# Intra-chunk score matmuls of the HGRN2 heads split into 64-column tiles, with the matching score gather and PSUM preparation

A Trainium2 kernel in raw Bass, reviewed for correctness before it was run.

## The reference

~~~python
import jax, jax.numpy as jnp
from jax import lax
import numpy as np
D_MODEL = 2048
BATCH = 1
SEQ = 256
DEPTH = 1
CHUNK = 64
EPS = 1e-6
ATTN_HEADS = 16
ATTN_KV_HEADS = 2
ATTN_HEAD_DIM = 64
ATTN_GROUP = ATTN_HEADS // ATTN_KV_HEADS
ATTN_WIDTH = ATTN_HEADS * ATTN_HEAD_DIM
ATTN_KV_WIDTH = ATTN_KV_HEADS * ATTN_HEAD_DIM
WINDOW = 128
WINDOW_CHUNKS = WINDOW // CHUNK
HG_WIDTH = D_MODEL - ATTN_WIDTH
HG_EXPAND = 128
HG_HEADS = HG_WIDTH // HG_EXPAND
HG_KEY_DIM = HG_EXPAND
HG_VAL_DIM = HG_WIDTH // HG_HEADS
HG_KEY_WIDTH = HG_HEADS * HG_KEY_DIM
D_MIX = ATTN_WIDTH + HG_WIDTH
D_FF = 5632
CONV_WIDTH = 3
SPLIT_SIZES = (ATTN_WIDTH, ATTN_KV_WIDTH, ATTN_KV_WIDTH, HG_KEY_WIDTH, HG_KEY_WIDTH, HG_WIDTH, HG_WIDTH)
SPLIT_POINTS = tuple(int(s) for s in np.cumsum(SPLIT_SIZES)[:-1])
D_IN_PROJ = int(sum(SPLIT_SIZES))
kernel_name = "hybrid_swa_hgrn2_convffn"
def rms_norm(x, gain):
    xf = x.astype(jnp.float32)
    y = xf * lax.rsqrt(jnp.mean(xf * xf, axis=-1, keepdims=True) + EPS)
    return (y * gain.astype(jnp.float32)).astype(x.dtype)
def alibi_slopes(n_heads):
    return jnp.asarray(np.array([2.0 ** (-8.0 * (h + 1) / n_heads) for h in range(n_heads)], dtype=np.float32))
def sliding_window_attention(q, k, v, q_gain, k_gain, sinks):
    B, S = q.shape[0], q.shape[1]
    nc = S // CHUNK
    qc = rms_norm(q.reshape(B, nc, CHUNK, ATTN_KV_HEADS, ATTN_GROUP, ATTN_HEAD_DIM), q_gain)
    kc = rms_norm(k.reshape(B, nc, CHUNK, ATTN_KV_HEADS, ATTN_HEAD_DIM), k_gain)
    vc = v.reshape(B, nc, CHUNK, ATTN_KV_HEADS, ATTN_HEAD_DIM)
    def band(t):
        tp = jnp.pad(t, ((0, 0), (WINDOW_CHUNKS - 1, 0), (0, 0), (0, 0), (0, 0)))
        return jnp.concatenate([tp[:, j:j + nc] for j in range(WINDOW_CHUNKS)], axis=2)
    kb, vb = band(kc), band(vc)
    scores = jnp.einsum('bnqhgd,bnkhd->bnhgqk', qc, kb).astype(jnp.float32) * (ATTN_HEAD_DIM ** -0.5)
    chunk_idx = jnp.arange(nc)
    q_pos = chunk_idx[:, None] * CHUNK + jnp.arange(CHUNK)[None, :]
    k_pos = (chunk_idx[:, None] - (WINDOW_CHUNKS - 1)) * CHUNK + jnp.arange(WINDOW)[None, :]
    dist = jnp.abs(q_pos[:, :, None] - k_pos[:, None, :]).astype(jnp.float32)
    valid = k_pos >= 0
    slopes = alibi_slopes(ATTN_HEADS).reshape(ATTN_KV_HEADS, ATTN_GROUP)
    scores = scores - slopes[None, None, :, :, None, None] * dist[None, :, None, None, :, :]
    scores = jnp.where(valid[None, :, None, None, None, :], scores, -1e30)
    sink = jnp.broadcast_to(sinks.astype(jnp.float32).reshape(1, 1, ATTN_KV_HEADS, ATTN_GROUP, 1, 1),
                            scores.shape[:-1] + (1,))
    probs = jax.nn.softmax(jnp.concatenate([scores, sink], axis=-1), axis=-1)[..., :-1]
    out = jnp.einsum('bnhgqk,bnkhd->bnqhgd', probs.astype(vb.dtype), vb)
    return out.reshape(B, S, ATTN_WIDTH)
def hgrn2(q, f, i, g, lower_bound, norm_gain):
    B, S = q.shape[0], q.shape[1]
    nc = S // CHUNK
    out_dtype = q.dtype
    qf = jax.nn.silu(q.astype(jnp.float32))
    forget = lower_bound + (1.0 - lower_bound) * jax.nn.sigmoid(f.astype(jnp.float32))
    kf = 1.0 - forget
    log_f = jnp.log(forget)
    def to_chunks(t, d):
        return t.reshape(B, nc, CHUNK, HG_HEADS, d).transpose(1, 0, 3, 2, 4)
    xs = (to_chunks(qf, HG_KEY_DIM), to_chunks(kf, HG_KEY_DIM),
          to_chunks(log_f, HG_KEY_DIM), to_chunks(i.astype(jnp.float32), HG_VAL_DIM))
    causal = jnp.tril(jnp.ones((CHUNK, CHUNK), dtype=bool))
    def step(state, inp):
        q_c, k_c, lf_c, v_c = inp
        b = jnp.cumsum(lf_c, axis=-2)
        rel = b[..., :, None, :] - b[..., None, :, :]
        decay = jnp.exp(jnp.where(causal[:, :, None], rel, -jnp.inf))
        scores = jnp.einsum('bhtd,bhsd,bhtsd->bhts', q_c, k_c, decay)
        intra = jnp.einsum('bhts,bhsv->bhtv', scores, v_c)
        inter = jnp.einsum('bhtd,bhdv->bhtv', q_c * jnp.exp(b), state)
        b_last = b[..., -1:, :]
        new_state = (jnp.exp(b_last)[..., 0, :, None] * state
                     + jnp.einsum('bhsd,bhsv->bhdv', k_c * jnp.exp(b_last - b), v_c))
        return new_state, intra + inter
    state0 = jnp.zeros((B, HG_HEADS, HG_KEY_DIM, HG_VAL_DIM), jnp.float32)
    _, ys = lax.scan(step, state0, xs)
    o = ys.transpose(1, 0, 3, 2, 4).reshape(B, S, HG_HEADS, HG_VAL_DIM)
    o = rms_norm(o, norm_gain)
    o = o * jax.nn.silu(g.astype(jnp.float32)).reshape(B, S, HG_HEADS, HG_VAL_DIM)
    return o.reshape(B, S, HG_WIDTH).astype(out_dtype)
def conv_ffn(h, w_up, conv_w, conv_b, w_down):
    S = h.shape[1]
    u = h @ w_up
    up = jnp.pad(u, ((0, 0), (CONV_WIDTH - 1, 0), (0, 0)))
    u = sum(conv_w[j] * up[:, j:j + S] for j in range(CONV_WIDTH)) + conv_b
    a, b = jnp.split(u, 2, axis=-1)
    return (jax.nn.silu(a) * b) @ w_down
def setup_inputs(seed: int = 0) -> dict:
    key = jax.random.key(seed)
    ks = jax.random.split(key, 16)
    nrm = jax.random.normal
    return {
        "x": nrm(ks[0], (BATCH, SEQ, D_MODEL), jnp.float32),
        "attn_norm": 1.0 + 0.02 * nrm(ks[1], (DEPTH, D_MODEL), jnp.float32),
        "w_in": nrm(ks[2], (DEPTH, D_MODEL, D_IN_PROJ), jnp.float32) * D_MODEL ** -0.5,
        "q_norm": 1.0 + 0.02 * nrm(ks[3], (DEPTH, ATTN_HEAD_DIM), jnp.float32),
        "k_norm": 1.0 + 0.02 * nrm(ks[4], (DEPTH, ATTN_HEAD_DIM), jnp.float32),
        "attn_sinks": 0.5 * nrm(ks[5], (DEPTH, ATTN_HEADS), jnp.float32),
        "hg_lb_logits": 0.5 * nrm(ks[6], (DEPTH + 1, HG_KEY_WIDTH), jnp.float32),
        "hg_norm": 1.0 + 0.02 * nrm(ks[7], (DEPTH, HG_VAL_DIM), jnp.float32),
        "w_out": nrm(ks[8], (DEPTH, D_MIX, D_MODEL), jnp.float32) * D_MIX ** -0.5,
        "ffn_norm": 1.0 + 0.02 * nrm(ks[9], (DEPTH, D_MODEL), jnp.float32),
        "w_ffn_up": nrm(ks[10], (DEPTH, D_MODEL, 2 * D_FF), jnp.float32) * D_MODEL ** -0.5,
        "ffn_conv_w": nrm(ks[11], (DEPTH, CONV_WIDTH, 2 * D_FF), jnp.float32) * CONV_WIDTH ** -0.5,
        "ffn_conv_b": 0.01 * nrm(ks[12], (DEPTH, 2 * D_FF), jnp.float32),
        "w_ffn_down": nrm(ks[13], (DEPTH, D_FF, D_MODEL), jnp.float32) * D_FF ** -0.5,
    }
def reference(x, attn_norm, w_in, q_norm, k_norm, attn_sinks, hg_lb_logits, hg_norm, w_out,
              ffn_norm, w_ffn_up, ffn_conv_w, ffn_conv_b, w_ffn_down):
    lower_bounds = jnp.cumsum(jax.nn.softmax(hg_lb_logits.astype(jnp.float32), axis=0), axis=0)
    for l in range(DEPTH):
        h = rms_norm(x, attn_norm[l])
        p = h @ w_in[l]
        aq, ak, av, hq, hf, hi, hg = jnp.split(p, SPLIT_POINTS, axis=-1)
        attn_out = sliding_window_attention(aq, ak, av, q_norm[l], k_norm[l], attn_sinks[l])
        hg_out = hgrn2(hq, hf, hi, hg, lower_bounds[l], hg_norm[l])
        mix = jnp.concatenate([attn_out, hg_out], axis=-1)
        x = x + mix @ w_out[l]
        h = rms_norm(x, ffn_norm[l])
        x = x + conv_ffn(h, w_ffn_up[l], ffn_conv_w[l], ffn_conv_b[l], w_ffn_down[l])
    return x
_drawn_inputs = setup_inputs
def setup_inputs(seed=0):
    import zlib
    import numpy as np
    out = dict(_drawn_inputs(seed))
    spreads = {}
    factors = {'attn_norm': 3.967,
     'q_norm': 8.0,
     'k_norm': 8.0,
     'attn_sinks': 8.0,
     'hg_norm': 6.236,
     'ffn_norm': 11.593,
     'ffn_conv_b': 24.499}
    for name, (base, spread) in spreads.items():
        noise = np.random.default_rng([zlib.crc32(name.encode()), seed]).standard_normal(out[name].shape)
        drawn = base * np.exp(spread * noise) if base else spread * noise
        out[name] = __import__('jax').numpy.asarray(drawn.astype(out[name].dtype))
    for name, factor in factors.items():
        out[name] = (out[name] * factor).astype(out[name].dtype)
    return out
~~~

## The kernel before

This version passed the check below.

Parts that the change does not touch are left out, as marked.

~~~python
import concourse.bass as bass
from concourse import mybir
from contextlib import ExitStack
F32 = mybir.dt.float32
F32R = mybir.dt.float32r
I32 = mybir.dt.int32
ACT = mybir.ActivationFunctionType
ALU = mybir.AluOpType
AX = mybir.AxisListType.X
P = 128
D_MODEL, SEQ, CHUNK = 2048, 256, 64
EPS = 1e-6
HEADS, KV_HEADS, HEAD_DIM = 16, 2, 64
HG_HEADS, HG_DIM = 8, 128
D_FF, CONV = 5632, 3
KT = D_MODEL // P
KT_FF = D_FF // P
TT = SEQ // P
RING = 4
FREE = 1
BANK_PAIRS = 2
GC = 256
GT = 512
Q_GROUPS = HEADS * HEAD_DIM // GC
PAIRS = HG_HEADS // 2
COL_Q, COL_KV = 0, HEADS * HEAD_DIM
COL_HQ = COL_KV + 2 * KV_HEADS * HEAD_DIM
COL_HF = COL_HQ + HG_HEADS * HG_DIM
COL_HI = COL_HF + HG_HEADS * HG_DIM
COL_HG = COL_HI + HG_HEADS * HG_DIM
BLOCK = 4
LEVELS = [4, 8, 16, 32, 64]
MASKED_LEVELS = LEVELS[:-1]
NL = len(LEVELS)
HALF = P // 2
UP_GROUPS = D_FF // GC
OUT_GROUPS = D_MODEL // GT
NORM_ROUNDS = [(0, 0), (1, 0), (0, 1), (1, 1), (2, 0), (2, 1), (3, 0), (3, 1)]
NORM_ROUNDS_OF_UNIT = [3, 4, 6, 8]
Q_F0 = 1 + Q_GROUPS
QUADS_OUT = KT // 8
Q_OUT = Q_F0 + 4 * PAIRS
Q_UP = Q_OUT + QUADS_OUT * OUT_GROUPS
Q_DOWN = Q_UP + 2 * UP_GROUPS
DOWN_UNITS = KT_FF // 2
G_OUT = 0
G_UP = G_OUT + OUT_GROUPS
G_DOWN = G_UP + 2 * UP_GROUPS
KEYS = P + (SEQ - CHUNK)
FAR = -1e34
EXP_MAX = 2.0 ** 62
FORGET_MIN = 2.0 ** -63
def hybrid_layer(nc, x, attn_norm, w_in, q_norm, k_norm, sinks, lb_logits, hg_norm, w_out,
                 ffn_norm, w_up, conv_w, conv_b, w_down, out):
    ctx = ExitStack()
    with ctx:
        def sb(name, shape, dt=F32):
            return ctx.enter_context(nc.sbuf_tensor(name, shape, dt))
        def sem(name):
            return ctx.enter_context(nc.semaphore(name))
        xt = sb("xt", [P, TT, D_MODEL])
        hs = sb("hs", [P, KT, 2 * SEQ], F32R)
        raw = sb("raw", [P, RING, 1024])
        w_hi = sb("w_hi", [P, RING, 1024], F32R)
        w_lo = sb("w_lo", [P, RING, 1024], F32R)
        ident = sb("ident", [P, P])
        head_mean = sb("head_mean", [P, P])
        all_mean = sb("all_mean", [P, P])
        slopes = sb("slopes", [P, HEADS])
        sink = sb("sink", [P, HEADS])
        eps = sb("eps", [P, 1])
        rows = sb("rows", [P, 1 + 1 + CONV, P])
        N_SMALL = 2 * HG_HEADS + 3 + 2 * KT
        N_CONV = 2 * D_FF // P
# ... lines 75 to 82 left out
        K_GAIN = 2 * HG_HEADS + 1
        HG_GAIN = 2 * HG_HEADS + 2
        X_GAIN = [2 * HG_HEADS + 3, 2 * HG_HEADS + 3 + KT]
        C_BIAS = N_SMALL
# ... lines 87 to 101 left out
        place = list(small)
        level_mask = sb_at(place, "level_mask", [P, NL - 1, TT, HALF])
        block_mask = sb_at(place, "block_mask", [P, TT, P])
        tile_start = sb_at(place, "tile_start", [P, 2 * SEQ])
        dist = sb_at(place, "dist", [P, KEYS])
        place = list(small)
        U = sb_at(place, "U", [P, 2, SEQ + 2])
        C = sb_at(place, "C", [P, 2, 2, SEQ])
# ... lines 110 to 112 left out
        FE = sb_at(place, "FE", [P, 2, SEQ])
        setup_place = list(place)
        QE = sb_at(place, "QE", [P, 2, SEQ])
        GE = sb_at(place, "GE", [P, 2, SEQ])
        IE = sb_at(place, "IE", [P, 2, SEQ])
        V = sb_at(place, "V", [P, 2, TT, P])
        SG = sb_at(place, "SG", [P, 2 * SEQ])
        SQ = sb_at(place, "SQ", [P, 2 * SEQ])
        RS = sb_at(place, "RS", [P, 2 * SEQ])
        ST = sb_at(place, "ST", [P, 2, 3, P])
        shared = list(place)
        K = sb_at(place, "K", [P, 2, SEQ])
        LF = sb_at(place, "LF", [P, 2 * SEQ])
        B = sb_at(place, "B", [P, 2 * SEQ])
        XK = sb_at(place, "XK", [P, NL, 2 * SEQ])
        attention_place = list(place)
        QB = sb_at(place, "QB", [P, 2 * SEQ])
        KB = sb_at(place, "KB", [P, 2 * SEQ])
        twice_centre = sb_at(place, "twice_centre", [P, 2 * SEQ // BLOCK])
        E = sb_at(place, "E", [P, NL + 1, 2, 2 * SEQ // 2])
        place = list(setup_place)
        SM = sb_at(place, "SM", [P, 8, P])
        mask_work = sb_at(place, "mask_work", [P, NL, P])
        place = list(attention_place)
        kz = sb_at(place, "kz", [P, KV_HEADS * 2, SEQ])
        vt = sb_at(place, "vt", [P, 3, P])
        QN = sb_at(place, "QN", [P, 2, SEQ])
        PR = sb_at(place, "PR", [P, 4, KEYS])
# ... lines 141 to 143 left out
        PT = sb_at(place, "PT", [P, 2, 2, 2, 2, P])
# ... lines 145 to 151 left out
        bank = [ctx.enter_context(nc.psum_tensor(f"bank{i}", [P, 512], F32)) for i in range(8)]
# ... lines 153 to 214 left out
        CROSS, WITHIN = slice(P, 2 * P), 2 * P
        def level_columns(l):
            return l // 4, (l % 4) * P
        def halves(ap, width):
# ... lines 219 to 274 left out
        def _(pool):
# ... lines 276 to 299 left out
            pool.wait_ge(x_transposed, 2 * KT // 4)
            pool.memset(XK[:, :, :], 0.0).then_inc(xk_cleared, 1)
        @block.scalar
        def _(act):
# ... lines 304 to 318 left out
            def h_hi_round(which, k, t, n, out_b):
                act.wait_ge(x_transposed, n + 1)
                for i in range(4):
                    col = X_GAIN[which] + 4 * k + i
                    last = act.activation(hs[:, 4 * k + i, t * P:(t + 1) * P], out_b[:, i * P:(i + 1) * P],
                                          ACT.Identity, scale=cols[:, col:col + 1])
                last.then_inc(h_hi, 1)
            for t in range(TT):
                act.wait_ge(x_loaded[t], 16)
# ... lines 328 to 347 left out
            act.wait_ge(units_used, 2 * RING)
            act.activation(SQ[:, 0:SEQ], bank[0][:, 0:SEQ], ACT.Square).then_inc(att_squared, 1)
            act.copy(FE[:, 1, :], bank[0][:, SEQ:2 * SEQ]).then_inc(v_copied, 1)
            make_hi(2, 0)
            att_rms(0, SEQ)
# ... lines 353 to 381 left out
            def attention(g, quad):
                act.wait_ge(units_used, (quad + 1) * RING)
                act.activation(SQ[:, :], bank[(quad - 1) % 2][:, :], ACT.Square).then_inc(att_squared, 1)
                if g:
                    copy_pt(g - 1, 0)
# ... lines 387 to 434 left out
            def i_slot(j, quad):
# ... lines 436 to 442 left out
                act.activation(KB[:, :], QB[:, :], ACT.Exp, scale=-0.5)
                act.activation(QB[:, :], QB[:, :], ACT.Exp, scale=0.5).then_inc(decays_made, 1)
                sigmoid_rest(j * 3 + 1)
                for i in range(1, RING):
# ... lines 447 to 456 left out
            def f_slot_of_next(j, quad):
# ... lines 458 to 470 left out
                act.copy(mix[:, bass.ds(j * 2 + KT // 2, 2), 0:SEQ],
                         RS[:, :].rearrange("p (a t) -> p a t", a=2)).then_inc(hg_hi, 1)
            q_slot(0, Q_F0 + 1, attention_ends=True)
            with act.Fori(0, PAIRS - 1) as j:
                i_slot(j, j * 4 + Q_F0 + 2)
# ... lines 476 to 481 left out
            def second_norm(n):
                act.wait_ge(groups_evacuated, G_OUT + n + 1 + BANK_PAIRS)
                c = slice(n * GT, (n + 1) * GT)
                for t in range(TT):
                    act.activation(squares[:, t, c], xt[:, t, c], ACT.Square,
                                   accum_out=ss_part[:, t, n:n + 1]).then_inc(x_squared, 1)
                for t in range(TT):
                    h_hi_round(1, n, t, (KT // 4 + n) * TT + t, bank[4 + t])
            for i in range(RING):
                make_hi(Q_OUT + 2, i)
# ... lines 492 to 507 left out
            act.wait_ge(row_spread, 1)
            act.activation(x_rms_row[:, :], bank[6][:, 0:SEQ], ACT.Identity, scale=float(HG_DIM))\
                .then_inc(row_made, 1)
            make_hi(Q_UP + 1, 3)
# ... lines 512 to 545 left out
            for n in range(OUT_GROUPS):
                for u in range(n * DOWN_UNITS, (n + 1) * DOWN_UNITS):
                    if u >= 2 * RING:
                        make_hi(Q_DOWN + u // RING, u % RING)
                    if n and u == n * DOWN_UNITS + 2 * RING:
                        store(n - 1)
            c = slice((OUT_GROUPS - 1) * GT, OUT_GROUPS * GT)
            for t in range(TT):
                act.wait_ge(last_added, t + 1)
                act.dma_start(out_v[:, t, c], xt[:, t, c]).then_inc(stored, 16)
            act.wait_ge(stored, 16 * (OUT_GROUPS - 1 + TT))
        @block.vector
        def _(dve):
            def make_lo(quad, i):
                dve.wait_ge(units_hi, quad * RING + i + 1)
                dve.tensor_tensor(w_lo[:, i, :], raw[:, i, :], w_hi[:, i, :].bitcast(F32), ALU.subtract)\
                    .then_inc(units_split, 1)
            def evacuate(group, n, units, dst):
                dve.wait_ge(units_used, units + RING)
                b0, b1 = pair_of(group)
                dve.tensor_reduce(dst[:, 0, :], b0[:, :].rearrange("p (h t) -> p t h", h=2), AX, ALU.add)
                dve.tensor_reduce(dst[:, 1, :], b1[:, :].rearrange("p (h t) -> p t h", h=2), AX, ALU.add)\
                    .then_inc(u_summed, 1)
                dve.wait_ge(u_summed, n + 1)
                dve.tensor_tensor(dst, dst, x_rms_row[:, :].rearrange("p (c t) -> p c t", c=1)
                                  .broadcast_to([P, 2, SEQ]), ALU.mult).then_inc(groups_evacuated, 1)
            def h_lo_round(which, k, t, n, out_b):
                dve.wait_ge(h_hi, n + 1)
                for i in range(4):
                    col = X_GAIN[which] + 4 * k + i
                    tokens = slice(t * P, (t + 1) * P)
                    last = dve.scalar_tensor_tensor(hs[:, 4 * k + i, SEQ + t * P:SEQ + (t + 1) * P],
                                                    out_b[:, i * P:(i + 1) * P], cols[:, col:col + 1],
                                                    hs[:, 4 * k + i, tokens].bitcast(F32),
                                                    ALU.mult, ALU.subtract)
                last.then_inc(h_lo, 1)
            dve.memset(head_mean[:, :], 0.0).then_inc(mask_step, 1)
            dve.wait_ge(mask_step, 1)
            for h in range(2):
                s = slice(h * HEAD_DIM, (h + 1) * HEAD_DIM)
                dve.memset(head_mean[s, s], 1.0 / HEAD_DIM)
            for t in range(TT):
                dve.wait_ge(x_rs, t + 1)
                for k in range(KT // 4):
                    c = slice(k * GT, (k + 1) * GT)
                    dve.tensor_scalar(squares[:, t, c], xt[:, t, c], ss[:, t:t + 1], None, ALU.mult)\
                        .then_inc(x_scaled, 1)
                if t == 0:
                    dve.wait_ge(rows_transposed, 1)
                    dve.tensor_copy(cols[:, 0:N_SMALL], bank[3][:, 0:N_SMALL]).then_inc(cols_made, 1)
            dve.wait_ge(cols_made, 1)
            for n, (k, t) in enumerate(NORM_ROUNDS):
                h_lo_round(0, k, t, n, bank[4 + n % 4])
                if n + 1 in NORM_ROUNDS_OF_UNIT:
                    make_lo(0, NORM_ROUNDS_OF_UNIT.index(n + 1))
            make_lo(1, 0)
            dve.wait_ge(rows_transposed, 2)
            dve.tensor_copy(cols[:, N_SMALL:], bank[3][:, N_SMALL:N_SMALL + (1 + CONV) * N_CONV])\
                .then_inc(cols_made, 1)
            l0, l1 = cols[:, 0:HG_HEADS], cols[:, HG_HEADS:2 * HG_HEADS]
            dve.tensor_scalar(q_gain[:, :], cols[:, 2 * HG_HEADS:2 * HG_HEADS + 1], HEAD_DIM ** -0.5,
                              None, ALU.mult)
            dve.tensor_tensor(lb_t[:, 0, :], l0, l1, ALU.max).then_inc(param_step, 1)
            dve.wait_ge(param_step, 1)
            dve.tensor_tensor(lb_t[:, 1, :], l0, lb_t[:, 0, :], ALU.subtract)
            dve.tensor_tensor(lb_t[:, 2, :], l1, lb_t[:, 0, :], ALU.subtract).then_inc(param_step, 1)
            dve.wait_ge(param_exp, 1)
            dve.tensor_tensor(lb_t[:, 3, :], lb_t[:, 1, :], lb_t[:, 2, :], ALU.add).then_inc(param_step, 1)
            dve.wait_ge(param_step, 3)
            dve.reciprocal(lb_t[:, 0, :], lb_t[:, 3, :]).then_inc(param_step, 1)
            dve.wait_ge(param_step, 4)
            dve.tensor_tensor(lb[:, :], lb_t[:, 1, :], lb_t[:, 0, :], ALU.mult).then_inc(param_step, 1)
            dve.wait_ge(param_step, 5)
# ... lines 619 to 624 left out
            dve.tensor_tensor(ints[:, 3, :], ints[:, 0, :], ints[:, 1, :], ALU.bitwise_xor)\
                .then_inc(mask_step, 1)
            apart = ints[:, 5:8, :].rearrange("p a b -> p (a b)")[:, 0:KEYS]
            dve.scalar_tensor_tensor(dist[:, :], apart, -1.0, apart, ALU.mult, ALU.min)\
                .then_inc(mask_step, 1)
# ... lines 630 to 633 left out
            for l, w in enumerate(MASKED_LEVELS):
                dve.tensor_scalar(mask_work[:, l, :], SM[:, 0, :], float(w), None, ALU.is_ge)
            dve.tensor_scalar(mask_work[:, NL - 1, :], ints[:, 2, :], 0.0, None, ALU.is_ge).then_inc(mask_step, 1)
            dve.wait_ge(mask_step, 5)
            for l, w in enumerate(MASKED_LEVELS):
                dve.scalar_tensor_tensor(mask_work[:, l, :], SM[:, 0, :], 2.0 * w,
                                         mask_work[:, l, :], ALU.is_lt, ALU.mult)
            for t in range(TT):
                dve.scalar_tensor_tensor(block_mask[:, t, :], SM[:, 0, :], float(BLOCK),
                                         mask_work[:, NL - 1, :], ALU.is_lt, ALU.mult)
            first, second = slice(0, CHUNK), slice(CHUNK, P)
            dve.memset(dist[first, CHUNK:P], FAR)
            dve.memset(dist[first, P + 2 * CHUNK:P + 3 * CHUNK], FAR)
            dve.memset(dist[second, P:P + CHUNK], FAR).then_inc(mask_step, 1)
            dve.wait_ge(mask_step, 6)
            for l, w in enumerate(MASKED_LEVELS):
                _, work_right = halves(mask_work[:, l, :], w)
                _, before_right = halves(SM[:, 4, :], w)
                for t in range(TT):
                    last = dve.tensor_tensor(level_mask[:, l, t, :].rearrange("p (n w) -> p n w", w=w),
                                             work_right, before_right, ALU.mult)
            last.then_inc(masks_made, 1)
            for half in range(2):
                dve.memset(kz[(1 - half) * HEAD_DIM:(2 - half) * HEAD_DIM, half::2, :], 0.0)\
# ... lines 658 to 661 left out
            dve.wait_ge(att_rs, 1)
            dve.scalar_tensor_tensor(QN[:, 0, :], bank[0][:, 0:SEQ], cols[:, K_GAIN:K_GAIN + 1], RS[:, 0:SEQ],
                                     ALU.mult, ALU.mult).then_inc(qk_normed, 1)
            dve.wait_ge(qk_normed, 1)
# ... lines 666 to 672 left out
            def bias_and_max(g, h):
# ... lines 674 to 677 left out
                dve.scalar_tensor_tensor(PR[:, h, :], dist[:, :], slopes[:, n:n + 1],
                                         bank_s[h % 2][:, 0:KEYS], ALU.mult, ALU.add).then_inc(biased, 1)
                dve.wait_ge(biased, n + 1)
                if g:
                    dve.wait_ge(sink_made, n - 3)
                dve.tensor_reduce(top[:, h, 0:1], PR[:, h, 0:P], AX, ALU.max)
                dve.tensor_reduce(top[:, h, 1:2], PR[:, h, P:KEYS], AX, ALU.max).then_inc(max_made, 1)
                dve.wait_ge(max_made, n + 1)
                dve.tensor_scalar(top[:, h, :], top[:, h, :], sink[:, n:n + 1], -1.0,
# ... lines 687 to 706 left out
            def attention(g, quad):
                dve.wait_ge(att_rs, g + 2)
                dve.scalar_tensor_tensor(QN[:, :, :].rearrange("p a t -> p (a t)"),
                                         bank[(quad - 1) % 2][:, :], q_gain[:, :],
                                         RS[:, :], ALU.mult, ALU.mult).then_inc(qk_normed, 1)
                make_lo(quad + 1, 0)
# ... lines 713 to 740 left out
            def scale_k(l):
                w = LEVELS[l]
                k_left, _ = halves(K[:, :, :].rearrange("p a t -> p (a t)"), w)
                x_left, _ = halves(XK[:, l, :], w)
                return dve.tensor_tensor(x_left, k_left, E[:, l, 0, :].rearrange("p (n w) -> p n w", w=w),
                                         ALU.mult)
# ... lines 747 to 751 left out
            def q_slot(j, quad, attention_ends=False):
# ... lines 753 to 768 left out
                for l in range(4):
                    left_exponents(l)
                    last = right_exponents(l)
                last.then_inc(exponents_made, 1)
                make_lo(quad + 1, 3)
                in_blocks = B[:, :].rearrange("p (n w) -> p n w", w=BLOCK)
                centre = twice_centre[:, :].rearrange("p (n w) -> p n w", w=1)
                dve.tensor_tensor(centre, in_blocks[:, :, 1:2], in_blocks[:, :, 2:3], ALU.add)\
                    .then_inc(centre_made, 1)
                for l in range(4, NL):
                    left_exponents(l)
                    right_exponents(l)
                left_exponents(NL)
                dve.wait_ge(centre_made, j + 1)
                dve.scalar_tensor_tensor(QB[:, :].rearrange("p (n w) -> p n w", w=BLOCK), in_blocks, 2.0,
                                         centre.broadcast_to([P, 2 * SEQ // BLOCK, BLOCK]),
                                         ALU.mult, ALU.subtract).then_inc(exponents_made, 1)
            def i_slot(j, quad):
                clamp(j * 3 + 1)
                dve.wait_ge(xk_cleared, 1)
                make_lo(quad + 1, 0)
                dve.wait_ge(decays_made, j * 2 + 1)
                for l in range(4):
                    scale_k(l)
                dve.wait_ge(sg_made, j * 3 + 2)
                q = QE[:, :, :].rearrange("p a t -> p (a t)")
                dve.tensor_tensor(q, bank_q[:, :], SG[:, :], ALU.mult).then_inc(silu_q, 1)
                make_lo(quad + 1, 1)
                dve.wait_ge(decays_made, j * 2 + 2)
                for l in range(4, NL):
                    scale_k(l)
                dve.tensor_tensor(E[:, NL, 0, :].rearrange("p (h t) -> p h t", h=2), K[:, :, 0:P],
                                  E[:, NL, 0, :].rearrange("p (h t) -> p h t", h=2), ALU.mult)
                dve.tensor_tensor(KB[:, :], K[:, :, :].rearrange("p a t -> p (a t)"), KB[:, :], ALU.mult)
                make_lo(quad + 1, 2)
                dve.wait_ge(silu_q, j + 1)
                for l in range(NL + 1):
                    scale_q(l)
                dve.tensor_tensor(QB[:, :], q, QB[:, :], ALU.mult).then_inc(q_scaled, 1)
                make_lo(quad + 1, 3)
            def gather_scores(j, h):
                n = j * 2 + h
                dve.wait_ge(levels_made, n + 1)
                st = ST[:, h, 0:TT, :].rearrange("p t c -> p (t c)")
                banks = bank_scores[h]
                b, at = level_columns(NL - 1)
                _, st_right = halves(st, HALF)
                dve.tensor_copy(st_right, banks[b][:, at:at + P].rearrange("p (t c) -> p t c", t=TT))\
                    .then_inc(st_written, 1)
                dve.tensor_copy(ST[:, h, TT, :], banks[1][:, CROSS])
                for l, w in enumerate(MASKED_LEVELS):
                    b, at = level_columns(l)
                    _, st_right = halves(st, w)
                    dve.wait_ge(st_written, n * NL + l + 1)
                    dve.sem_inc(st_turn, 1)
                    dve.copy_predicated(
                        st_right,
                        level_mask[:, l, :, :].rearrange("p t c -> p (t c)").bitcast(I32)
                        .rearrange("p (n w) -> p n w", w=w),
                        banks[b][:, at:at + P].rearrange("p (n w) -> p n w", w=w)).then_inc(st_written, 1)
                dve.wait_ge(st_written, (n + 1) * NL)
                dve.sem_inc(st_turn, 1)
                dve.copy_predicated(st, block_mask[:, :, :].rearrange("p t c -> p (t c)").bitcast(I32),
                                    banks[1][:, WITHIN:WITHIN + TT * P]).then_inc(st_made, 1)
            def g_slot(j, quad):
                make_lo(quad + 1, 0)
                make_lo(quad + 1, 1)
                gather_scores(j, 0)
                make_lo(quad + 1, 2)
                gather_scores(j, 1)
                make_lo(quad + 1, 3)
            def f_slot_of_next(j, quad):
                clamp(j * 3 + 2)
                make_lo(quad + 1, 0)
                dve.wait_ge(sg_made, j * 3 + 3)
                ge = GE[:, :, :].rearrange("p a t -> p (a t)")
                dve.tensor_tensor(ge, bank_g[:, :], SG[:, :], ALU.mult).then_inc(silu_g, 1)
                make_lo(quad + 1, 1)
                dve.wait_ge(o_rs, j + 1)
                dve.tensor_tensor(SQ[:, :], RS[:, :], bank_o[:, :], ALU.mult).then_inc(o_normed, 1)
                dve.wait_ge(o_normed, j + 1 + FREE)
                dve.scalar_tensor_tensor(RS[:, :], SQ[:, :], cols[:, HG_GAIN:HG_GAIN + 1], ge,
                                         ALU.mult, ALU.mult).then_inc(o_gated, 1)
                make_lo(quad + 1, 2)
# ... lines 853 to 855 left out
                dve.tensor_tensor(mix[:, rows_of, SEQ:2 * SEQ],
                                  RS[:, :].rearrange("p (a t) -> p a t", a=2),
                                  mix[:, rows_of, 0:SEQ].bitcast(F32), ALU.subtract).then_inc(hg_lo, 1)
            q_slot(0, Q_F0 + 1, attention_ends=True)
            with dve.Fori(0, PAIRS - 1) as j:
                i_slot(j, j * 4 + Q_F0 + 2)
# ... lines 862 to 867 left out
            def add_to_x(group, units, n):
                dve.wait_ge(units_used, units + RING)
                c = bass.ds(n * GT, GT)
                for t in range(TT):
                    last = dve.tensor_tensor(xt[:, t, c], xt[:, t, c], pair_of(group)[t][:, :], ALU.add)
                last.then_inc(groups_evacuated, 1)
            def second_norm(n):
                for t in range(TT):
                    h_lo_round(1, n, t, (KT // 4 + n) * TT + t, bank[4 + t])
            for i in range(RING):
                make_lo(Q_OUT + 2, i)
# ... lines 879 to 944 left out
        def _(pe):
            def transpose(dst, src, n=P):
                return pe.transpose(dst, src, ident[0:n, 0:n])
            def norm_round(n):
# ... lines 949 to 952 left out
                for i in range(4):
                    last = transpose(bank[4 + n % 4][:, i * P:(i + 1) * P],
                                     squares[:, t, (4 * k + i) * P:(4 * k + i + 1) * P])
                last.then_inc(x_transposed, 1)
            def second_norm(n):
                pe.wait_ge(groups_evacuated, G_OUT + n + 1 + BANK_PAIRS)
                if n:
                    pe.wait_ge(h_lo, (KT // 4 + n) * TT)
                for t in range(TT):
                    for i in range(4):
                        last = transpose(bank[4 + t][:, i * P:(i + 1) * P],
                                         xt[:, t, (4 * n + i) * P:(4 * n + i + 1) * P])
                    last.then_inc(x_transposed, 1)
            def unit_channels(quad, i, group):
                pe.wait_ge(units_split, quad * RING + i + 1 + RING)
                banks = pair_of(group)
                for k in range(4):
                    for b in range(2):
# ... lines 971 to 973 left out
                        last = pe.matmul(banks[b][:, 0:SEQ], w_lo[:, i, c], x_k[:, 0:SEQ], start=False,
                                         stop=(i == RING - 1 and k == 3))
                last.then_inc(units_used, 1)
            def unit_w_in(quad, i, dst):
                pe.wait_ge(units_split, quad * RING + i + 1 + RING)
                for k in range(4):
                    x_hi, x_lo = hs[:, 4 * i + k, 0:SEQ], hs[:, 4 * i + k, SEQ:2 * SEQ]
                    for b in range(2):
# ... lines 982 to 986 left out
                        last = pe.matmul(o, w_lo[:, i, c], x_hi, start=False,
                                         stop=(i == RING - 1 and k == 3), skip_group_check=True)
                last.then_inc(units_used, 1)
            def unit_tokens(quad, i, group, src, k0, k_all, signal_first_tile=False):
                pe.wait_ge(units_split, quad * RING + i + 1 + RING)
                banks = pair_of(group)
                for t in range(TT):
                    for k in range(2):
                        hi, lo = w_hi[:, i, k * GT:(k + 1) * GT], w_lo[:, i, k * GT:(k + 1) * GT]
                        x_hi = src[:, k0 + k, t * P:(t + 1) * P]
                        x_lo = src[:, k0 + k, SEQ + t * P:SEQ + (t + 1) * P]
                        pe.matmul(banks[t][:, :], x_hi, hi, start=(k0 + k == 0), stop=False)
                        pe.matmul(banks[t][:, :], x_hi, lo, start=False, stop=False)
                        last = pe.matmul(banks[t][:, :], x_lo, hi, start=False, stop=(k0 + k == k_all - 1))
                    if t == 0 and signal_first_tile:
                        last.then_inc(first_tile_done, 1)
                last.then_inc(units_used, 1)
            pe.wait_ge(pool_done, 1)
            norm_round(0)
            pe.wait_ge(small_loaded, 16 * (2 + 1 + 4 + 1))
            transpose(bank[3][:, 0:N_SMALL], rows[0:N_SMALL, 0, :], N_SMALL).then_inc(rows_transposed, 1)
            for n in range(1, 7):
                norm_round(n)
            for i in range(RING):
                pe.wait_ge(h_lo, NORM_ROUNDS_OF_UNIT[i])
                unit_w_in(0, i, bank[0])
                if i == 0:
                    norm_round(7)
                    pe.wait_ge(conv_loaded, 16 * (1 + CONV + 1))
                    pe.wait_ge(cols_made, 1)
                    for c in range(1 + CONV):
                        at = N_SMALL + c * N_CONV
                        last = transpose(bank[3][:, at:at + N_CONV], rows[0:N_CONV, 1 + c, :], N_CONV)
                    last.then_inc(rows_transposed, 1)
            unit_w_in(1, 0, bank[1])
            pe.wait_ge(att_squared, 1)
            pe.matmul(bank[7][:, 0:SEQ], head_mean[:, :], SQ[:, 0:SEQ], start=True, stop=True)\
                .then_inc(att_mean, 1)
            pe.wait_ge(v_copied, 1)
# ... lines 1026 to 1028 left out
            for i in range(1, RING):
                unit_w_in(1, i, bank[1])
            def scores(g, pair):
                kv = g // (Q_GROUPS // KV_HEADS)
                if g * 2 + pair:
                    pe.wait_ge(biased, g * 4 + 2 * pair)
                rows_of = [slice(half * HEAD_DIM, (half + 1) * HEAD_DIM) for half in range(2)]
                for half in range(2):
                    r = rows_of[half]
                    pe.matmul(bank_s[half][:, 0:P], QN[r, pair, 0:P], kz[r, kv * 2 + half, 0:P],
                              start=True, stop=True)
                for half in range(2):
                    r = rows_of[half]
                    pe.matmul(bank_s[half][:, P:KEYS], QN[r, pair, P:2 * P], kz[r, kv * 2 + half, CHUNK:SEQ],
                              start=True, stop=True).then_inc(scores_made, 1)
            def turn_p(g, h):
                n = g * 4 + h
# ... lines 1046 to 1050 left out
                transpose(out_b[:, P:2 * P], PR[:, h, P:2 * P])
                transpose(out_b[0:CHUNK, 2 * P:3 * P], PR[:, h, 2 * P:KEYS]).then_inc(p_transposed, 1)
            def times_v(g):
                pe.wait_ge(pt_made, g * 4 + 4)
                if g:
                    pe.wait_ge(att_lo, g)
                kv = g // (Q_GROUPS // KV_HEADS)
                c = slice(kv * HEAD_DIM, (kv + 1) * HEAD_DIM)
                o = [bank_o_att[half * HEAD_DIM:(half + 1) * HEAD_DIM, :]
                     .rearrange("p (a t q) -> p a t q", a=2, t=TT) for half in range(2)]
                for half in range(2):
                    pe.matmul(o[half][:, :, 0, :], vt[:, 0, c], PT[:, g % 2, 0, half, :, :], start=True, stop=True)
                for half in range(2):
                    pe.matmul(o[half][:, :, 1, :], vt[:, 1, c], PT[:, g % 2, 1, half, :, :], start=True, stop=False)
                for half in range(2):
                    last = pe.matmul(o[half][:, :, 1, CHUNK:P], vt[:, 2, c], PT_tail[:, g % 2, half, :, :],
                                     start=False, stop=True)
                last.then_inc(pv_made, 1)
            def attention(g, quad):
                dst = bank[quad % 2]
                pe.wait_ge(qk_normed, g + 1)
                unit_w_in(quad, 0, dst)
                pe.wait_ge(att_squared, g + 2)
                pe.matmul(bank_m[:, :], head_mean[:, :], SQ[:, :], start=True, stop=True)\
                    .then_inc(att_mean, 1)
                if g:
                    turn_p(g - 1, 2)
                    turn_p(g - 1, 3)
                unit_w_in(quad, 1, dst)
                pe.wait_ge(qk_normed, g + 2)
                pe.wait_ge(kz_made, 6)
                scores(g, 0)
                if g:
                    times_v(g - 1)
                unit_w_in(quad, 2, dst)
                pe.wait_ge(vt_made, 1)
                pe.wait_ge(tails_cleared, 1)
                scores(g, 1)
                unit_w_in(quad, 3, dst)
                turn_p(g, 0)
                turn_p(g, 1)
            for g in range(Q_GROUPS):
                attention(g, g + 2)
            def q_slot(quad):
                for i in range(RING):
                    unit_w_in(quad, i, bank_q)
            def i_slot(j, quad):
                pe.wait_ge(sg_exp, j * 3 + 1)
                for i in range(RING):
                    unit_w_in(quad, i, bank_i)
            def head_scores(h):
                banks = bank_scores[h]
                for t in range(TT):
                    c = slice(h * SEQ + t * P, h * SEQ + (t + 1) * P)
                    right = slice((h * TT + t) * HALF, (h * TT + t + 1) * HALF)
                    for l in range(NL):
                        b, at = level_columns(l)
                        at += t * HALF
                        pe.matmul(banks[b][:, at:at + HALF], XK[:, l, c], E[:, l, 1, right], start=True, stop=True)
                    pe.matmul(banks[1][:, WITHIN + t * P:WITHIN + (t + 1) * P], KB[:, c], QB[:, c],
                              start=True, stop=True)
                tile = slice(h * P, (h + 1) * P)
                pe.matmul(banks[1][:, CROSS], E[:, NL, 0, tile], E[:, NL, 1, tile], start=True, stop=True)\
                    .then_inc(levels_made, 1)
            def g_slot(j, quad):
                pe.wait_ge(silu_q, j + 1)
                unit_w_in(quad, 0, bank_g)
                pe.wait_ge(o_normed, j + FREE)
                pe.wait_ge(i_copied, j + 1)
                for h in range(2):
                    for t in range(TT):
                        last = transpose(bank_v[:, (h * TT + t) * P:(h * TT + t + 1) * P],
                                         IE[:, h, t * P:(t + 1) * P])
                last.then_inc(i_transposed, 1)
                unit_w_in(quad, 1, bank_g)
                pe.wait_ge(q_scaled, j + 1)
                head_scores(0)
                unit_w_in(quad, 2, bank_g)
                pe.wait_ge(v_made, j + 1)
                head_scores(1)
                unit_w_in(quad, 3, bank_g)
            def output(j):
                pe.wait_ge(st_made, j * 2 + 2 + FREE)
                for h in range(2):
                    o = h * SEQ
                    pe.matmul(bank_o[:, o:o + P], V[:, h, 0, :], ST[:, h, 0, :], start=True, stop=True)
                    pe.matmul(bank_o[:, o + P:o + SEQ], V[:, h, 0, :], ST[:, h, 2, :], start=True, stop=False)
                    last = pe.matmul(bank_o[:, o + P:o + SEQ], V[:, h, 1, :], ST[:, h, 1, :],
                                     start=False, stop=True)
                last.then_inc(o_made, 1)
            def output_mean(j):
                pe.wait_ge(o_squared, j + 1)
                pe.matmul(bank_mean[:, :], all_mean[:, :], SQ[:, :], start=True, stop=True)\
                    .then_inc(o_mean, 1)
            def f_slot_of_next(j, quad):
                unit_w_in(quad, 0, bank_f)
                output(j)
                unit_w_in(quad, 1, bank_f)
                output_mean(j)
                unit_w_in(quad, 2, bank_f)
# ... lines 1151 to 1188 left out
            for i in range(RING):
                unit_channels(Q_UP + 1, i, G_UP + 1)
                if i == 0:
                    pe.wait_ge(x_diag, TT)
                    pe.matmul(bank[6][:, 0:SEQ], all_mean[:, :],
                              rms_diag[:, :, :].rearrange("p t c -> p (t c)"),
                              start=True, stop=True).then_inc(row_spread, 1)
            with pe.Fori(1, UP_GROUPS) as g:
                for ab in range(2):
# ... lines 1198 to 1209 left out
_INS = ["x", "attn_norm", "w_in", "q_norm", "k_norm", "attn_sinks", "hg_lb_logits", "hg_norm", "w_out",
        "ffn_norm", "w_ffn_up", "ffn_conv_w", "ffn_conv_b", "w_ffn_down"]
_LAYER = {"w_in", "w_out", "w_ffn_up", "ffn_conv_w", "w_ffn_down"}
def kernel(**inputs):
# ... lines 1214 to 1219 left out
    for name in _INS:
# ... lines 1221 to 1224 left out
        args.append(nc.dram_tensor(f"in_{name}_dram", a.shape, _mybir.dt.from_np(a.dtype),
                                   kind="ExternalInput").ap())
    out = nc.dram_tensor("out_dram", (SEQ, D_MODEL), _mybir.dt.float32, kind="ExternalOutput").ap()
# ... lines 1228 to 1231 left out
~~~

## The change

Within a 128-token tile, every decay level below 64 and the 4-wide diagonal blocks only need scores between keys and queries of the same 64-token half. The change computes just those diagonal pieces as pairs of 64-column matmuls that write partitions 0:64 and 64:128. The 64-wide level computes only the keys of the first half against the queries of the second. The gather copies that level into the first 64 partitions only, and PSUM columns that no matmul writes before the predicated copies read them are zeroed at the start.

~~~diff
--- before.py
+++ after.py
@@ -34,8 +34,9 @@
 NL = len(LEVELS)
 HALF = P // 2
 UP_GROUPS = D_FF // GC
 OUT_GROUPS = D_MODEL // GT
+COLUMN_TILES = [slice(0, HALF), slice(HALF, P)]
 NORM_ROUNDS = [(0, 0), (1, 0), (0, 1), (1, 1), (2, 0), (2, 1), (3, 0), (3, 1)]
 NORM_ROUNDS_OF_UNIT = [3, 4, 6, 8]
 Q_F0 = 1 + Q_GROUPS
 QUADS_OUT = KT // 8
@@ -578,8 +579,10 @@
                                                     out_b[:, i * P:(i + 1) * P], cols[:, col:col + 1],
                                                     hs[:, 4 * k + i, tokens].bitcast(F32),
                                                     ALU.mult, ALU.subtract)
                 last.then_inc(h_lo, 1)
+            for b in (2, 3):
+                dve.memset(bank[b][:, KEYS:], 0.0)
             dve.memset(head_mean[:, :], 0.0).then_inc(mask_step, 1)
             dve.wait_ge(mask_step, 1)
             for h in range(2):
                 s = slice(h * HEAD_DIM, (h + 1) * HEAD_DIM)
@@ -812,9 +815,9 @@
                 st = ST[:, h, 0:TT, :].rearrange("p t c -> p (t c)")
                 banks = bank_scores[h]
                 b, at = level_columns(NL - 1)
                 _, st_right = halves(st, HALF)
-                dve.tensor_copy(st_right, banks[b][:, at:at + P].rearrange("p (t c) -> p t c", t=TT))\
+                dve.tensor_copy(st_right[0:HALF], banks[b][0:HALF, at:at + P].rearrange("p (t c) -> p t c", t=TT))\
                     .then_inc(st_written, 1)
                 dve.tensor_copy(ST[:, h, TT, :], banks[1][:, CROSS])
                 for l, w in enumerate(MASKED_LEVELS):
                     b, at = level_columns(l)
@@ -1099,20 +1102,29 @@
                 for i in range(RING):
                     unit_w_in(quad, i, bank_i)
             def head_scores(h):
                 banks = bank_scores[h]
+                tile = slice(h * P, (h + 1) * P)
+                pe.matmul(banks[1][:, CROSS], E[:, NL, 0, tile], E[:, NL, 1, tile], start=True, stop=True)
                 for t in range(TT):
-                    c = slice(h * SEQ + t * P, h * SEQ + (t + 1) * P)
-                    right = slice((h * TT + t) * HALF, (h * TT + t + 1) * HALF)
-                    for l in range(NL):
+                    token, right = h * SEQ + t * P, (h * TT + t) * HALF
+                    b, at = level_columns(NL - 1)
+                    at += t * HALF
+                    pe.matmul(banks[b][0:HALF, at:at + HALF], XK[:, NL - 1, token:token + HALF],
+                              E[:, NL - 1, 1, right:right + HALF], start=True, stop=True)
+                    for l in range(NL - 1):
                         b, at = level_columns(l)
                         at += t * HALF
-                        pe.matmul(banks[b][:, at:at + HALF], XK[:, l, c], E[:, l, 1, right], start=True, stop=True)
-                    pe.matmul(banks[1][:, WITHIN + t * P:WITHIN + (t + 1) * P], KB[:, c], QB[:, c],
-                              start=True, stop=True)
-                tile = slice(h * P, (h + 1) * P)
-                pe.matmul(banks[1][:, CROSS], E[:, NL, 0, tile], E[:, NL, 1, tile], start=True, stop=True)\
-                    .then_inc(levels_made, 1)
+                        for s in COLUMN_TILES:
+                            q = slice(s.start // 2, s.stop // 2)
+                            pe.matmul(banks[b][s, at + q.start:at + q.stop],
+                                      XK[:, l, token + s.start:token + s.stop],
+                                      E[:, l, 1, right + q.start:right + q.stop], start=True, stop=True)
+                    at = WITHIN + t * P
+                    for s in COLUMN_TILES:
+                        last = pe.matmul(banks[1][s, at + s.start:at + s.stop], KB[:, token + s.start:token + s.stop],
+                                         QB[:, token + s.start:token + s.stop], start=True, stop=True)
+                last.then_inc(levels_made, 1)
             def g_slot(j, quad):
                 pe.wait_ge(silu_q, j + 1)
                 unit_w_in(quad, 0, bank_g)
                 pe.wait_ge(o_normed, j + FREE)
~~~

## The check

The check is the build for the chip, then a run in the instruction-level simulator with its race detector on. The run must end, and the outputs must be finite and agree with the reference within bounds. The ways it can end:

A. it passes
B. a data race: two accesses to the same memory (SBUF, PSUM or DRAM) that nothing orders, a PSUM bank conflict among them
C. a semaphore race: a wait that different increments can meet, or an increment or clear that is not ordered with a wait and can change what the wait sees
D. deadlock or hang: instructions wait on each other for ever, whether the build finds the cycle, the simulator stops, or the run times out
E. NaN or inf turns up in an output or on the way
F. wrong values: finite, but they differ from the reference by more than the check allows
G. a read of memory that was never written or still holds another tile's data, or an access out of bounds
H. the build refuses the kernel: no space, an operand or instruction that the hardware rules do not allow, or a check of the builder such as low-precision accumulation
I. the chip stops the program with an error

## The review, before the run

**Which scores are still computed.** `level_mask` keeps pairs with xor in [w, 2w) and the key before the query.
- For w ≤ 32 a 2w block lies inside one 64-token half. That half holds 64/(2w) blocks, so its right-half queries number 32: indices 0:32 for the first half and 32:64 for the second.
- `q = slice(s.start // 2, s.stop // 2)` gives exactly those indices, against keys `token + s.start:token + s.stop`.
- `block_mask` requires xor < 4, so it too lies inside the two 64×64 diagonal pieces of WITHIN.
- At w = 64 the keys are tokens 0:64 and the queries are the 64 right columns. `XK[:, NL - 1, token:token + HALF]` supplies the keys.
- Every position a mask selects is therefore freshly written.

**Indices.** The largest `right` is (1·2+1)·64 = 192, and 192+64 = 256 is the extent of E's last dimension. The largest `token` is 384, and 384+128 = 512. Level columns, CROSS (128:256) and WITHIN (256:512) still fill each bank exactly.

**PSUM read but no longer written.** `copy_predicated` still reads whole `banks[b][:, at:at + P]` and WITHIN ranges, so their off-diagonal parts hold old data.
- Banks 4–7 were filled on all partitions and 512 columns by the eight norm rounds.
- Banks 0 and 1 were filled by the projections.
- Banks 2 and 3 appear to be `bank_s`, which attention writes only in 0:KEYS = 0:320 on all partitions.
- The new `dve.memset(bank[b][:, KEYS:], 0.0)` covers 320:512, so no never-written column remains. Unselected stale values are not copied.

**Order of the new memset.** Bank 3 also receives the parameter transposes, up to column 51+4·88 = 403, which overlaps the memset.
- PE reaches those transposes after `norm_round(0)`, which reads `squares`. DVE writes `squares` after the memset and signals `x_scaled`.
- The wait in `norm_round` is in omitted lines, but it must exist for the data.
- DVE then waits on `rows_transposed`, and its own `mask_step` wait also follows the memset. No other engine needs banks 2 or 3 that early.

**Least trusted place: ST on partitions 64:128, right columns.**
- The old full-height `tensor_copy` wrote zeros there, because XK is zero for those keys at the last level. The new copy writes only `st_right[0:HALF]`.
- Non-causal positions there must now be zero from an earlier clear. The predicated copies never touch them, so one clear would last over all pairs and both heads.
- The left query half always needed such a clear. PE's wait `st_made, j * 2 + 2 + FREE` carries one increment beyond the two per pair, which fits an initial clear of ST.
- That clear is in omitted lines. If it covered only the left columns, `output` would read unwritten bytes.
- ST does not overlap `SM` or `mask_work`. They take 1664 words from `setup_place`, while ST starts 3584 words in.

**Semaphores.**
- `levels_made` still rises once per `head_scores`, now on the last WITHIN tile. PE matmuls complete in program order, so it covers CROSS and both column tiles.
- `times_v` already signals several column tiles with one increment.
- `st_written` still rises by 1+4 = NL per head, matching `n * NL + l + 1`.
- CROSS moved first, but `q_scaled` and, for head 1, `v_made` are waited on before the whole function.

**Reuse.** The next pair's matmuls follow `output(j)`, which waits for both gathers of pair j. The two heads use different score banks, as before.

**Accumulation flags and hardware rules.**
- Each new matmul is `start=True, stop=True`, so nothing accumulates and clearing bits elsewhere in the bank does no harm.
- Outputs start at partition 0 or 64 with 64 stationary columns, a shape `times_v` already uses. The PSUM page of the Trainium skill allows different column tiles to write disjoint partitions of one bank.
- The memset is fp32, so the PSUM write-width rule holds.

**Numerics.** Contraction and operands are unchanged; only discarded products and the last level's zeros disappear.

Chances: A 79%, B 4%, C 1%, D 1%, E 4%, F 4%, G 4%, H 3%, I 0%.

Forecast: A

## The result

The version passed the check. It also gave the right result on a Trainium2 chip.

## An earlier try

An earlier version of this change read memory that it had not written, or went out of bounds:

~~~text
RuntimeError: Attempt to read data for psum tensor bank2 (id: 3) accessed memory that's partially uninitialized
~~~

From that version to this one:

~~~diff
--- before.py
+++ after.py
@@ -574,18 +574,20 @@
                 dve.wait_ge(h_hi, n + 1)
                 for i in range(4):
                     col = X_GAIN[which] + 4 * k + i
                     tokens = slice(t * P, (t + 1) * P)
                     last = dve.scalar_tensor_tensor(hs[:, 4 * k + i, SEQ + t * P:SEQ + (t + 1) * P],
                                                     out_b[:, i * P:(i + 1) * P], cols[:, col:col + 1],
                                                     hs[:, 4 * k + i, tokens].bitcast(F32),
                                                     ALU.mult, ALU.subtract)
                 last.then_inc(h_lo, 1)
+            for b in (2, 3):
+                dve.memset(bank[b][:, KEYS:], 0.0)
             dve.memset(head_mean[:, :], 0.0).then_inc(mask_step, 1)
             dve.wait_ge(mask_step, 1)
             for h in range(2):
                 s = slice(h * HEAD_DIM, (h + 1) * HEAD_DIM)
                 dve.memset(head_mean[s, s], 1.0 / HEAD_DIM)
             for t in range(TT):
                 dve.wait_ge(x_rs, t + 1)
                 for k in range(KT // 4):
                     c = slice(k * GT, (k + 1) * GT)
~~~

## Which parts matter

Each of these was run through the same check:

- the change without its part at lines 582 to 582 (from `dve.memset(head_mean[:, :], 0.0).then_inc(mask_step, 1)`) of the kernel before: read memory that it had not written, or went out of bounds ("RuntimeError: Attempt to read data for psum tensor bank2 (id: 3) accessed memory that's partially uninitialized")
- the change without its part at lines 1103 to 1114 (from `for t in range(TT):`) of the kernel before: passed the check

## Why

**What the change needs.** Of each level below 64 and of WITHIN, the new matmuls write only the diagonal pieces. The gather's predicated copies still read the full ranges, for example `banks[b][:, at:at + P]` and `banks[1][:, WITHIN:WITHIN + TT * P]`. For these copies two things must hold: every position a mask selects is freshly written, and every other byte read was written at some time.

**Selected positions.**
- For w of 4 to 32, both tokens of a selected pair lie in one 64-token half. `q = slice(s.start // 2, s.stop // 2)` picks that half's 32 right-column queries, and `s` picks its keys.
- The 4-wide blocks of WITHIN also lie inside the two 64 by 64 pieces.
- Had `q` paired the first half's keys with the second half's queries, positions that a mask selects would hold old data and the values would be wrong. This was not run.

**Bytes read but not selected.** This is the place the runs decide. The earlier try lacked the memset, and so did the run with that part left out. Both stopped with "Attempt to read data for psum tensor bank2 (id: 3) accessed memory that's partially uninitialized". The old full-height matmuls filled those columns; the new ones leave their off-diagonal parts alone.

The cure is `dve.memset(bank[b][:, KEYS:], 0.0)` with KEYS = 128 + 192 = 320. Attention's score matmuls write 0:320 on all partitions of the `bank_s` banks, which appear to be banks 2 and 3 (their mapping is left out), and the memset covers 320:512. The zero itself matters little: a predicated copy discards unselected values, and the old contents elsewhere in these banks are not zero.

The message names only bank 2. Bank 3 gets 51 + 4·88 = 403 columns of parameter transposes, so by the writers printed its columns 403:512 also need the memset. No run isolates this.

**Where the memset stands.** It comes before the transposes into bank 3. PE reaches them after `norm_round(0)`, which reads `squares`, and DVE writes `squares` later than the memset. The wait itself is left out above, but the race detector found nothing. A memset between the second transposes and the copy into `cols[:, N_SMALL:]` would erase columns 320:403, which hold convolution parameters. This was not run.

**The narrowed copy.** `dve.tensor_copy(st_right[0:HALF], ...)` no longer writes the right columns of ST on partitions 64:128. The old copy put zeros there, because XK is zero for those keys at the last level. The run that kept the old matmuls but had the new copy and memset passed. So ST already holds suitable data there without that copy, and the passing version agrees. An earlier clear would explain it: the predicated copies leave the positions that no mask selects as they were. Such a clear would be in the lines left out.

With the new matmuls the narrowing is needed. The lower half of that level's bank columns holds older data, and a full-height copy would carry it into ST unmasked. No run shows this.

**Completion.** `last.then_inc(levels_made, 1)` sits on the last WITHIN matmul, and matmuls complete in program order, so one increment covers CROSS and all column tiles. Left on CROSS, now issued first, it could release the gather before the scores exist. This was not run.

**Accumulation.** Each new matmul is `start=True, stop=True`. Nothing accumulates across them, and clearing the bank's written-bits does not change data already there.

**Not settled.** The mapping of `bank_scores` is left out, so which predicated copy raised the error cannot be told. The matmul split is not needed for a pass, since its absence also passes. No timing is shown.

## On a chip

The version gave the right result on a Trainium2 chip, which closes the question for that run. By the PSUM page of the Trainium skill, nothing resets PSUM data between kernels within a process, and the first kernel of a fresh process reads 0.0, so the uninitialised read that stopped the earlier try would be expected to return old bytes or zeros on a chip. Since the predicated copies discard those bytes, that try might well give right values there; this was not run.

## The review in hindsight

The forecast was right. The deciding step was listing the columns that are "read but no longer written" and matching them with earlier writers. It ended in "The new `dve.memset(bank[b][:, KEYS:], 0.0)` covers 320:512, so no never-written column remains", which is the very place where the version without the memset fails.

The place named as least trusted, ST on partitions 64:128, was also well chosen, and the run with the old matmuls and the narrowed copy supports the conclusion.

One argument there was weaker than it reads. The extra FREE in `st_made, j * 2 + 2 + FREE` was taken as fitting a clear of ST, yet `pe.wait_ge(o_normed, j + FREE)` uses the same offset on a semaphore that counts something else. The offset alone does not show a clear. The better argument, also given, was that the left query half always needed such a clear. It does not show that the clear reached the right columns; for that the runs are the evidence.

The review also did not state that the narrowed copy becomes necessary once the lower half of the last level is no longer computed.

## What to carry to other kernels

When a producer is narrowed to the pieces that matter, list every consumer that still reads the full range, masked copies included: the simulator refuses a read of never-written PSUM even where a mask throws the value away. Check that every position a mask selects is still freshly written. For each range that is no longer written and whose values a mask discards, find a writer through the same tensor, with finite values, on all its partitions and columns that is ordered before the read, or add one. Place such a fill where no live data in the same bank can be erased. An unmasked consumer must not take the old data: if it is narrowed along with the producer, what its destination holds in the part it no longer writes must be checked.
